# A change to a kernel

A Trainium2 kernel in raw Bass. Each change is traced through the code before it is run; then its result is given, and at the end why.

## The inputs

From the reference program:

~~~python
D_MODEL = 2048
BATCH = 1
SEQ = 512
DEPTH = 1
CHUNK = 64
W_A = D_MODEL // 2
W_B = D_MODEL // 2
D_MIX = W_A + W_B
H_A = 8
D_K = W_A // H_A
D_V = W_A // H_A
CONV_WIDTH = 31
N_IN = 4 * W_A + 3 * W_B
EPS = 1e-6
LB_FLOOR = 1e-30
kernel_name = "hgrn2_conformer_hybrid_trunk"
_drawn_inputs = setup_inputs
def setup_inputs(seed: int = 0) -> dict:
    key = jax.random.key(seed)
    ks = jax.random.split(key, 12)
    f32 = jnp.float32
    x = jax.random.normal(ks[0], (BATCH, SEQ, D_MODEL), f32)
    pre_norm_g = 1.0 + 0.05 * jax.random.normal(ks[1], (DEPTH, D_MODEL), f32)
    post_norm_g = 1.0 + 0.05 * jax.random.normal(ks[2], (DEPTH, D_MODEL), f32)
    w_in = jax.random.normal(ks[3], (DEPTH, D_MODEL, N_IN), f32) * D_MODEL ** -0.5
    lb_logits = 0.5 * jax.random.normal(ks[4], (DEPTH, W_A), f32)
    hg_norm_g = 1.0 + 0.05 * jax.random.normal(ks[5], (DEPTH, D_V), f32)
    dw_kernel = jax.random.normal(ks[6], (DEPTH, CONV_WIDTH, W_B), f32) * CONV_WIDTH ** -0.5
    dw_bias = 0.02 * jax.random.normal(ks[7], (DEPTH, W_B), f32)
    conv_ln_g = 1.0 + 0.05 * jax.random.normal(ks[8], (DEPTH, W_B), f32)
    conv_ln_b = 0.02 * jax.random.normal(ks[9], (DEPTH, W_B), f32)
    w_out = jax.random.normal(ks[10], (DEPTH, D_MIX, D_MODEL), f32) * D_MIX ** -0.5
    return {"x": x, "pre_norm_g": pre_norm_g, "post_norm_g": post_norm_g, "w_in": w_in,
            "lb_logits": lb_logits, "hg_norm_g": hg_norm_g, "dw_kernel": dw_kernel,
            "dw_bias": dw_bias, "conv_ln_g": conv_ln_g, "conv_ln_b": conv_ln_b, "w_out": w_out}
def setup_inputs(seed=0):
    import zlib
    import numpy as np
    out = dict(_drawn_inputs(seed))
    spreads = {}
    factors = {'dw_bias': 3.836, 'conv_ln_g': 2.777, 'conv_ln_b': 7.651}
    for name, (base, spread) in spreads.items():
        noise = np.random.default_rng([zlib.crc32(name.encode()), seed]).standard_normal(out[name].shape)
        drawn = base * np.exp(spread * noise) if base else spread * noise
        out[name] = __import__('jax').numpy.asarray(drawn.astype(out[name].dtype))
    for name, factor in factors.items():
        out[name] = (out[name] * factor).astype(out[name].dtype)
    return out
~~~

## The kernel

This version passes the check below. Parts that the changes do not touch are left out, as marked.

~~~python
from contextlib import ExitStack
import concourse.bass as bass
from concourse import mybir
def build_layer(nc, x, pre_norm_g, post_norm_g, w_in, lb_logits, hg_norm_g, dw_kernel, dw_bias,
                conv_ln_g, conv_ln_b, w_out, out):
    fp32, fp32r, i8 = mybir.dt.float32, mybir.dt.float32r, mybir.dt.int8
    ALU, ACT, AX = mybir.AluOpType, mybir.ActivationFunctionType, mybir.AxisListType
    ds = bass.ds
    P = 128
    _, T, D = x.shape
    W_A = lb_logits.shape[1]
    W_B = dw_bias.shape[1]
    TAPS = dw_kernel.shape[1]
    H = W_A // P
    J = W_B // P
    KT = D // P
    HK = KT // 2
    TT = T // P
    UW = HK * P
    RING = 4
    EPS, LB_FLOOR = 1e-6, 1e-30
    Q_SCALE = float(P) ** -0.5
    LN2_50 = 34.657359027997264
    WARM = 20
    FIRST = (0, 2, 1, 3)
    AHEAD = 2
    HEAD_U = 8
    V_STEPS = [(kind, u) for kind in ("P1", "P2", "P5", "P7", "P6", "P3", "P4") for u in range(KT // 4)]
    UNITS = [("UG", 0, 0), ("UG", 0, 1), ("U", 0, 0), ("U", 0, 1)]
# ... lines 30 to 32 left out
        first, then = (vals_now, conv) if j == 1 else (conv, vals_now)
        UNITS += conv + vals_now if j == J - 1 else [unit for both in zip(first, then) for unit in both]
    N_HEAD = len(UNITS)
    UNIT_AT = {unit: n for n, unit in enumerate(UNITS)}
    SUMMED_IN_PLACE = ("P5", "P6", "P4")
    V_LOADS = [n for n, unit in enumerate(UNITS) if unit[1] not in SUMMED_IN_PLACE]
    V_RAW = {n: r for r, n in enumerate(V_LOADS)}
    NO_RAW = N_HEAD - len(V_LOADS)
    N_OUT = N_HEAD + H * HEAD_U
    CHUNKS = D // 512
    OUT_U = (W_A + W_B) // (2 * P)
    N_FAST = N_OUT + OUT_U
    HU = OUT_U // 2
    STEPS = [("P1", u) for u in range(HU)] + [("C", 0)] + [("P2", u) for u in range(HU)] + [("P5", u) for u in range(HU)]
    for at, kind in enumerate(("P6", "P7", "P3", "P4")):
        STEPS += [(kind, 0), (kind, 1), ("C", at + 1), (kind, 2), (kind, 3)]
    LAST_C = [("C", s) for s in range(5, OUT_U)]
    STEPS += LAST_C
    AT = {step: m for m, step in enumerate(STEPS)}
    N_END = N_FAST + len(STEPS)
    COL_C, COL_1, COL_2 = 512, 1024, 1536
    LOADS = [step for step in STEPS if step[0] not in ("P5", "P6", "P4")]
    RAW = {step: q for q, step in enumerate(LOADS)}
    def load_of(step):
        kind, u = step
        low, high = u, HU + u
        return {"P1": (low, COL_1), "P2": (high, COL_1), "C": (u, COL_C), "P3": (high, COL_2), "P7": (low, COL_2)}[kind]
    def added_to(kind, u):
        return {"P5": (u, COL_1), "P6": (HU + u, COL_2), "P7": (HU + u, COL_2), "P4": (HU + u, COL_1)}[kind]
    SUM_LANDED = {"P5": 16, "P6": 32, "P4": 48}
    SIDE = {step: i for i, step in enumerate([step for step in STEPS if step[0] in ("P5", "P6", "P7", "P3")])}
    SIDES = 3
    SUM_PARTS = ((0, 4), (4, 2), (6, 2))
    SUM_ORDER = [(n, at) for n in range(4) for at in range(3)]
    M_SUM = {done: at + 1 for at, done in enumerate(SUM_ORDER)}
    JOINED = {"c11": 2, "u2": 4, "u4": 5, "c22": 7, "u3": 9, "c12": 11, "c21": 13}
    SUM_OF = {"P7": 0, "P5": 1, "P6": 2, "P3": 3}
    COL_Q, COL_F, COL_V, COL_GA = 0, W_A, 2 * W_A, 3 * W_A
    COL_U, COL_UG, COL_GB = 4 * W_A, 4 * W_A + W_B, 4 * W_A + 2 * W_B
    HEAD_COLS = (COL_F, COL_Q, COL_GB, COL_GA)
    COL_V2 = COL_V + 512
    def v_load_of(kind, u):
        return {"P1": (u, COL_V), "P2": (KT // 4 + u, COL_V), "P7": (u, COL_V), "P3": (KT // 4 + u, COL_V2)}[kind]
    def v_added_to(kind, u):
        return {"P5": (u, COL_V), "P6": (KT // 4 + u, COL_V2), "P4": (KT // 4 + u, COL_V)}[kind]
    V_X, OUT_X = ("P1", "P5", "P6", "P4"), ("P1", "P5", "P7", "P4")
    V_LANDED = {"P5": 16, "P6": 32, "P4": 48}
    V_SIDE = {step: i for i, step in enumerate([step for step in V_STEPS if step[0] in ("P5", "P7", "P6", "P3")])}
    S_LANDED = {"P5": 48, "P7": 48, "P6": 80, "P3": 80}
    S_ADDS_AFTER = {6: ("then", "minus", 16), 8: ("first", "minus", 16),
# ... lines 83 to 86 left out
    ADDS_AFTER = {RING + 1: ("P5", KT // 4 - 1)}
# ... lines 88 to 90 left out
    BSUM_AFTER = 6
    V_JOINED = {"P2": 2, "P5": 4, "P7": 8, "P6": 14, "P3": 16, "P4": 18}
    TAPS_AT = {}
    def share_taps(j, first, counts):
        w = 0
        for s, k in enumerate(counts):
            TAPS_AT.setdefault(first + s, []).append((j, w, w + k))
            w += k
# ... lines 99 to 102 left out
    LEVELS = {0: 64, 1: 32, 4: 4}
    MID_K, MID_Q = 2, 3
    WHOLE = 2
    RUN, GROUP = 8, 32
    GROUPS = P // GROUP
    MID_W = [GROUP - RUN * (i + 1) for i in range(3)]
    MID_AT = [GROUPS * sum(MID_W[:i]) for i in range(4)]
    MID = MID_AT[3]
    NEAR = 3 * P // 2
    NEAR_COPIES = 4
    MID_COPIES = 6
    COPIES = NEAR_COPIES + WHOLE + MID_COPIES + 1
    FOUR_MASK, TWO_MASK, NEAR_MASK = MID, MID + P // 2, MID + P
    HALF = T // 2
    PAIRS = [0, 1, 2] + [H // 2 + q for q in range(J // 2)] + [3]
    MIX_AT = [2 * q + r for q in PAIRS for r in range(2)]
    ctx = ExitStack()
    with ctx:
        def sb(name, shape, dt=fp32):
            return ctx.enter_context(nc.sbuf_tensor(name, shape, dt))
        def sems(names):
            return [ctx.enter_context(nc.semaphore(n)) for n in names.split()]
        h_hi = sb("h_hi", [P, KT * T], fp32r)
        h_lo = sb("h_lo", [P, KT * T], fp32r)
        w_raw = sb("w_raw", [P, RING * UW])
        w_hi = sb("w_hi", [P, RING * UW], fp32r)
# ... lines 129 to 132 left out
        def part(n, k=1):
            return work[:, n * T:(n + k) * T]
# ... lines 135 to 139 left out
        SQ_U = 6
# ... lines 141 to 143 left out
        PADW = TAPS - 1 + T
# ... lines 145 to 147 left out
        V_SUM = {"P5": v_then, "P7": v_first, "P6": v_then, "P3": v_first}
# ... lines 149 to 171 left out
        NPAR = TAPS + 4
        par = sb("par", [P, NPAR * J + 1])
        par3 = par[:, 0:NPAR * J].rearrange("p (n j) -> p n j", j=J)
        HGC = NPAR * J
# ... lines 176 to 184 left out
        EPSB = epsb[:, 0:1]
        near_mask = mask[:, NEAR_MASK:]
        banks = ctx.enter_context(nc.psum_tensor("banks", [P, 8 * 512], fp32))
        def bank(n, k=1):
            return banks[:, n * 512:(n + k) * 512]
        def x_pair(th, k):
            return bank(2 + (k // 2) % 6)[:, (k % 2) * 2 * P:(k % 2 + 1) * 2 * P]
        def h_pair(h, th, k):
            return h[:, (th * KT + k) * 2 * P:(th * KT + k + 1) * 2 * P]
        LV0, LV1, XB, OB, SQB = bank(4), bank(5), bank(6), bank(7), bank(2)
        (gain_in, par_in, res_in, stored) = sems("gain_in par_in res_in stored")
        x_in = sems("x_in0a x_in0b x_in1a x_in1b x_in2 x_in3")
        raw_in = sems("raw_in0 raw_in1 raw_in2 raw_in3")
        (hi_done, lo_done, unit_done, pool_hi) = sems("hi_done lo_done unit_done pool_hi")
        (pool_c, ident_ready, masks_ready, par_t, par_ready, lb_v, lb_s) = sems(
            "pool_c ident_ready masks_ready par_t par_ready lb_v lb_s")
        (gain_t, gain_col, eps_ready, x_ss, x_rst, x_scaled, x_tr, x_hi, x_lo, x_sq, x_ln) = sems(
            "gain_t gain_col eps_ready x_ss x_rst x_scaled x_tr x_hi x_lo x_sq x_ln")
# ... lines 203 to 232 left out
        def cut(t, m, odd):
            return t.rearrange("p (g two m) -> p g two m", two=2, m=m)[:, :, odd, :]
        def mid(t, i, blocks=TT):
            t = t.rearrange("p (c x) -> p c x", c=blocks)[:, :, MID_AT[i]:MID_AT[i + 1]]
            return t.rearrange("p c (g w) -> p c g w", g=GROUPS)
        def after(t, i, blocks=TT):
            return t.rearrange("p (c g x) -> p c g x", c=blocks, g=GROUPS)[:, :, :, RUN * (i + 1):]
        def runs(t, m):
            return t.rearrange("p (g m) -> p g m", m=m)
        def every_block(m, blocks=TT):
            return m.rearrange("p (one t) -> p one t", one=1).broadcast_to([P, blocks, m.shape[1]])
        mix_t = mix[:, :].rearrange("p (m t) -> p m t", t=T)
        EARLY, LATE = slice(0, T // 2), slice(T // 2, T)
        def low(i, k, t):
            return mix_t[:, MIX_AT[i]:MIX_AT[i] + k, t]
        def high(i, k, t):
            return mix_t[:, MIX_AT[KT // 2 + i]:MIX_AT[KT // 2 + i] + k, t]
        def side(kind, u):
            return {"P5": low(2 * u, 2, LATE), "P6": high(2 * u, 2, LATE), "P3": high(2 * u, 2, EARLY),
                    "P7": low(2 * u, 2, EARLY)}[kind]
        def y_parts(tt):
            a = slice(tt % 2 * 512, (tt % 2 + 1) * 512)
            c = slice(tt * 512, (tt + 1) * 512)
            return (y0[:, c], y1[:, c], (pair_c11, pair_c21)[tt // 2][:, a], (pair_c12, pair_c22)[tt // 2][:, a])
        def out_parts(tt):
            return [(a, a + 512) for a in range(0, D - 512 if tt == TT - 1 else D, 512)]
        def run_pairs(m):
            return [(2 * m * r, m * r) for r in range(P // (2 * m))]
        def x_tr_count(th, k):
            return k // 4 + 1 if th == 0 else KT // 4 + k // 4 + 1
        def quarter(h, th, half):
            return h[:, (th * KT + half * HK) * 2 * P:(th * KT + (half + 1) * HK) * 2 * P]
        def tokens(h, kt):
            return h.rearrange("p (two k t) -> p k two t", two=2, k=KT)[:, kt, :, :]
        def both_halves(t):
            return t.rearrange("p (two t) -> p two t", two=2)
        def token_tile(h, kt, tt):
            at = (tt // 2 * KT + kt) * 2 * P + tt % 2 * P
            return h[:, at:at + P]
        def v_block(row, col, n):
            heads = mix[:, col * H // 2 * T:(col + 1) * H // 2 * T].rearrange("p (a c k) -> p c a k", a=H // 2, c=TT)
            return heads[:, 2 * row + n, :, :]
        def by_head(t):
            return t.rearrange("p (a k) -> p a k", k=P)
        def v_raw(kind, u):
            r = V_RAW[UNIT_AT["V", kind, u]] % RING
            return w_raw[:, r * UW:(r + 1) * UW]
        def held(eng, value):
            return value if isinstance(value, int) else eng.to_reg(value)
        def out_rows(s):
            return slice(2 * P * PAIRS[s], 2 * P * (PAIRS[s] + 1))
        @block.sync
        def _(sp):
            def load_unit(n, slot, src, width):
                sp.dma_start(w_raw[:, slot * UW:(slot + 1) * UW].rearrange("p (k c) -> p k c", c=width),
                             src.rearrange("(k p) c -> p k c", p=P)).then_inc(raw_in[slot], 16)
            def in_unit(n, slot, half, col):
                load_unit(n, slot, w_in[0, half * UW:(half + 1) * UW, ds(col, P)], P)
            def first_loads():
                for at, n in enumerate(FIRST):
                    if at == RING - 1:
                        x_load(2)
                        x_load(3)
                    in_unit(n, n, n % 2, (COL_UG, COL_U)[n // 2])
                par_loads()
            def v_rows(block):
                return slice(2 * P * block, 2 * P * (block + 1))
            def conv_load(n):
                if n in V_RAW:
                    r = V_RAW[n]
                    used = V_LOADS[r - RING]
                    sp.wait_ge(raw_in[r % RING], 16 * (r // RING))
                    sp.wait_ge(lo_done, FIRST.index(used) + 1 if used < RING else used + 1)
                    if UNITS[n][0] == "V":
                        block, col = v_load_of(*UNITS[n][1:])
# ... lines 308 to 317 left out
            def x_load(tt):
                if tt < 2:
                    for half in range(2):
                        a, b = half * UW, (half + 1) * UW
                        sp.dma_start(mix[:, tt * D + a:tt * D + b], x[0, tt * P:(tt + 1) * P, a:b]).then_inc(x_in[2 * tt + half], 16)
                else:
                    sp.dma_start(mix[:, tt * D:(tt + 1) * D], x[0, tt * P:(tt + 1) * P, :]).then_inc(x_in[2 + tt], 16)
            def par_loads():
                dwr = dw_kernel[0].rearrange("w (j c) -> (w j) c", c=P)
                R1 = TAPS * J - P
                sp.dma_start(stage[:, 0:P], dwr[0:P, :]).then_inc(par_in, 16)
                sp.dma_start(stage[0:R1, P:2 * P], dwr[P:TAPS * J, :]).then_inc(par_in, 16)
                sp.dma_start(stage[R1:R1 + J, P:2 * P], dw_bias[0].rearrange("(j c) -> j c", c=P)).then_inc(par_in, 16)
                for n, v in enumerate((conv_ln_g, conv_ln_b, lb_logits)):
                    sp.dma_start(stage[n * J:(n + 1) * J, 2 * P:3 * P], v[0].rearrange("(j c) -> j c", c=P)).then_inc(par_in, 16)
                sp.dma_start(stage[3 * J:3 * J + 1, 2 * P:3 * P], hg_norm_g).then_inc(par_in, 16)
# ... lines 334 to 338 left out
            with sp.Fori(0, H) as h:
                for u in range(HEAD_U):
                    n = N_HEAD + HEAD_U * h + u
                    cut_before = held(sp, n - RING + 1)
                    sp.wait_ge(raw_in[u % RING], 16)
                    sp.wait_ge(lo_done, cut_before)
                    in_unit(n, u % RING, u % 2, HEAD_COLS[u // 2] + h * P)
            for s in range(OUT_U):
                n = N_OUT + s
                sp.wait_ge(raw_in[s % RING], 16 * ((n - NO_RAW) // RING))
                sp.wait_ge(lo_done, n - RING + 1)
                load_unit(n, s % RING, w_out[0, out_rows(s), 0:512], 512)
            for q, step in enumerate(LOADS):
                n = N_FAST + q
                sp.wait_ge(raw_in[q % RING], 16 * ((n - NO_RAW) // RING))
                if q < RING:
                    sp.wait_ge(lo_done, n - RING + 1)
# ... lines 356 to 377 left out
        def _(pool):
            g = nc.gpsimd
            count = [0]
            def link(ins):
                count[0] += 1
                ins.then_inc(pool_c, 1)
                pool.wait_ge(pool_c, count[0])
            link(g.memset(ones[:], 1.0))
            link(g.memset(ident[:], 1.0))
# ... lines 387 to 389 left out
            def lo_unit(n, s, r):
                if not (isinstance(n, int) and n < RING):
                    pool.wait_ge(hi_done, n + 1)
                a = slice(s * UW, (s + 1) * UW)
                g.tensor_tensor(w_lo[:, a], w_raw[:, r * UW:(r + 1) * UW], w_hi[:, a].bitcast(fp32), ALU.subtract).then_inc(lo_done, 1)
            def mask_step(n, second):
                if n < 3:
# ... lines 397 to 413 left out
            def v_lo_unit(n, u):
                pool.wait_ge(hi_done, n + 1)
                a = slice(n % RING * UW, (n % RING + 1) * UW)
                g.tensor_tensor(w_lo[:, a], v_bsum[u], w_hi[:, a].bitcast(fp32), ALU.subtract).then_inc(lo_done, 1)
            def v_add_tokens(to, what, landed):
                dst, sem = (v_first, v_first_in) if to == "first" else (v_then, v_then_in)
                src = v_minus if what == "minus" else quarter(
                    h_hi if what.endswith("hi") else h_lo, what.startswith("late"), "high" in what).bitcast(fp32)
                if landed == 16:
                    pool.wait_ge(v_turned, 3 if to == "then" else 2)
                elif landed == 64:
                    pool.wait_ge(v_turned, 4 if to == "then" else 5)
                if landed > 16:
                    pool.wait_ge(sem, landed - 16)
                g.dma_start(dst, src, accum_op=ALU.add).then_inc(sem, 16)
            def v_side_rest(kind, u):
                i = V_SIDE[kind, u]
                pool.wait_ge(v_side_his, i + 1)
                g.tensor_tensor(side_lo[i % SIDES], V_SUM[kind][:, u * T:(u + 1) * T],
                                side_hi[i % SIDES].bitcast(fp32), ALU.subtract).then_inc(v_side_los, 1)
            def v_add_weights(kind, u):
                if kind == "P5":
                    pool.wait_ge(v_in[u], 16)
                else:
                    pool.wait_ge(v_added[u], V_LANDED[kind] - 16)
                if kind == "P6":
                    pool.wait_ge(lo_done, UNIT_AT["V", "P5", u] + 1)
                if kind == "P4":
                    pool.wait_ge(v_third, u + 1)
                    pool.wait_ge(lo_done, UNIT_AT["V", "P6", u] + 1)
                block, col = v_added_to(kind, u)
                g.dma_start(v_bsum[u].rearrange("p (k c) -> p k c", c=512),
                            w_in[0, 2 * P * block:2 * P * (block + 1), ds(col, 512)].rearrange("(k p) c -> p k c", p=P),
                            accum_op=ALU.add).then_inc(v_added[u], 16)
            pool.wait_ge(raw_in[2], 16)
            for half in range(2):
                a = slice(2 * UW + half * UW // 2, 2 * UW + (half + 1) * UW // 2)
                g.tensor_copy(w_hi[:, a], w_raw[:, a]).then_inc(pool_hi, 1)
            for n, ready, done in zip(FIRST[:3], (hi_done, pool_hi, hi_done), (1, 2, 2)):
                pool.wait_ge(ready, done)
                lo_unit(n, n, n)
            for u in range(HU - 1):
                v_add_weights("P5", u)
            for n in range(RING, N_HEAD):
                if n in V_RAW:
                    lo_unit(n, n % RING, V_RAW[n] % RING)
                else:
                    v_lo_unit(n, UNITS[n][2])
                if 6 <= n < 12:
                    link(mask_step(n - 6, False))
                    link(mask_step(n - 6, True))
                if n == 13:
# ... lines 466 to 470 left out
                if n in S_ADDS_AFTER:
                    v_add_tokens(*S_ADDS_AFTER[n])
            with pool.Fori(N_HEAD // RING, N_FAST // RING) as i:
                for s in range(RING):
                    lo_unit(RING * i + s, s, s)
            for n in (N_FAST, N_FAST + 1):
                lo_unit(n, n % RING, n % RING)
            def add_weights(kind, u, landed):
                s, col = added_to(kind, u)
                q = RAW.get((kind, u))
                to = bsum[u] if q is None else w_raw[:, q % RING * UW:(q % RING + 1) * UW]
                g.dma_start(to.rearrange("p (k c) -> p k c", c=512),
                            w_out[0, out_rows(s), ds(col, 512)].rearrange("(k p) c -> p k c", p=P),
                            accum_op=ALU.add).then_inc(landed, 16)
            for u in range(HU):
                pool.wait_ge(first_in[u], 16)
                add_weights("P5", u, added[u])
            for u in range(HU):
                pool.wait_ge(fast_lo, AT["P5", u] - 1)
                pool.wait_ge(added[u], 16)
                add_weights("P6", u, added[u])
            for u in range(HU):
                q = RAW["P7", u]
                pool.wait_ge(raw_in[q % RING], 16 * ((N_FAST - NO_RAW + q) // RING + 1))
                add_weights("P7", u, third_in[u])
            for u in range(HU):
                pool.wait_ge(fast_lo, AT["P6", u] - 1)
                pool.wait_ge(added[u], 32)
                add_weights("P4", u, added[u])
        @block.scalar
        def _(act):
            A = nc.scalar.activation
            def hi_unit(n, slot, q, first=False, squares=None, raw=None, units=1):
                raw = slot if raw is None else raw
                act.wait_ge(raw_in[raw], 16 * (q + 1))
                if squares is not None:
                    act.wait_ge(norm_done, squares)
                if not first:
                    act.wait_ge(unit_done, n - RING + 1)
                a = slice(slot * UW, (slot + 1) * UW)
                A(w_hi[:, a], w_raw[:, raw * UW:(raw + 1) * UW], ACT.Copy).then_inc(hi_done, units)
            def softplus_of_abs(src, tmp, sem, base):
                A(tmp, src, ACT.Abs).then_inc(sem, 1)
                act.wait_ge(sem, base + 1)
                A(tmp, tmp, ACT.Exp, scale=-1.0).then_inc(sem, 1)
                act.wait_ge(sem, base + 2)
                A(tmp, tmp, ACT.Ln, bias=1.0).then_inc(sem, 1)
            nc.scalar.preload_act_table_set("natural_log_exp_and_others")
            act.dma_start(grow, pre_norm_g[0].rearrange("(k c) -> k c", c=P)).then_inc(gain_in, 16)
            def x_root(tt, sums):
                act.wait_ge(x_ss, sums)
                A(rst[:, tt:tt + 1], ssq[:, tt:tt + 1], ACT.Ln, scale=1.0 / D, bias=EPSB).then_inc(x_ln, 1)
                act.wait_ge(x_ln, tt + 1)
                A(rst[:, tt:tt + 1], rst[:, tt:tt + 1], ACT.Exp, scale=-0.5).then_inc(x_rst, 1)
            def x_stats_halves(tt):
                for half in range(2):
                    act.wait_ge(x_in[2 * tt + half], 16)
                    A(gates[:, half * UW:(half + 1) * UW], mix[:, tt * D + half * UW:tt * D + (half + 1) * UW], ACT.Square,
                      accum_out=ssq[:, 4 + 2 * tt + half:5 + 2 * tt + half]).then_inc(x_sq, 1)
                act.wait_ge(x_sq, 2 * tt + 2)
                A(ssq[:, tt:tt + 1], ssq[:, 4 + 2 * tt:5 + 2 * tt], ACT.Identity,
                  bias=ssq[:, 5 + 2 * tt:6 + 2 * tt]).then_inc(x_ss, 1)
                x_root(tt, tt + 1)
            def x_hi_part(th, k):
                act.wait_ge(x_tr, x_tr_count(th, k))
                A(h_pair(h_hi, th, k), x_pair(th, k), ACT.Copy, scale=gcol[:, k:k + 1]).then_inc(x_hi, 1)
            def x_stats_shared(tt):
                for half, a, b in ((0, tt * D, tt * D + UW), (1, tt * D + UW, tt * D + UW + 3 * UW // 4)):
                    act.wait_ge(x_in[2 * tt + half], 16)
                    A(gates[:, half * UW:half * UW + b - a], mix[:, a:b], ACT.Square,
                      accum_out=ssq[:, 4 + 2 * tt + half:5 + 2 * tt + half]).then_inc(x_sq, 1)
                act.wait_ge(x_sq, 2 * tt + 2)
                act.wait_ge(x_bias, 2)
                x_root_biased(tt, ssq[:, 5 + 2 * tt:6 + 2 * tt], ssq[:, 9:10])
            def x_root_biased(tt, part, bias):
                A(rst[:, tt:tt + 1], part, ACT.Ln, scale=1.0 / D, bias=bias).then_inc(x_ln, 1)
                act.wait_ge(x_ln, tt + 1)
                A(rst[:, tt:tt + 1], rst[:, tt:tt + 1], ACT.Exp, scale=-0.5).then_inc(x_rst, 1)
            def x_scale_act(tt, first, end):
                act.wait_ge(x_rst, tt + 1)
                a = mix[:, tt * D + first:tt * D + end]
                A(a, a, ACT.Copy, scale=rst[:, tt:tt + 1]).then_inc(x_scaled_act, 1)
            act.wait_ge(eps_ready, 1)
            x_stats_halves(0)
            x_stats_shared(1)
            hi_unit(0, 0, 0, first=True)
            act.wait_ge(gain_col, 1)
            for k in range(12):
                x_hi_part(0, k)
            hi_unit(1, 1, 0, first=True)
            for k in range(12, KT):
                x_hi_part(0, k)
            act.wait_ge(x_in[4], 16)
            A(gates[:, 0:D], mix[:, 2 * D:3 * D], ACT.Square, accum_out=ssq[:, 2:3]).then_inc(x_ss, 1)
            x_root(2, 2)
            act.wait_ge(x_in[5], 16)
            A(gates[:, 0:UW], mix[:, 3 * D:3 * D + UW], ACT.Square, accum_out=ssq[:, 10:11]).then_inc(x_ss, 1)
            act.wait_ge(pool_hi, 2)
            act.wait_ge(raw_in[3], 16)
            first_half, then_half = slice(3 * UW, 3 * UW + UW // 2), slice(3 * UW + UW // 2, 4 * UW)
            A(w_hi[:, first_half], w_raw[:, first_half], ACT.Copy).then_inc(hi_half, 1)
            A(w_hi[:, then_half], w_raw[:, then_half], ACT.Copy).then_inc(hi_done, 2)
            act.wait_ge(x_ss, 3)
            act.wait_ge(x_bias, 3)
            x_root_biased(3, ssq[:, 10:11], ssq[:, 12:13])
            x_scale_act(3, 0, UW // 2)
            x_scale_act(3, UW // 2, UW)
            for k in range(KT):
                x_hi_part(1, k)
            late_low_hi, late_low_lo = (quarter(h, 1, 0).bitcast(fp32) for h in (h_hi, h_lo))
            act.wait_ge(x_lo, 2 * KT)
            A(v_minus, late_low_lo, ACT.Copy, scale=-1.0).then_inc(v_turned, 1)
            hi_unit(RING, 0, 1)
            act.wait_ge(lb_v, 1)
            A(lbw[:, 0:H], lbw[:, 0:H], ACT.Exp).then_inc(lb_s, 1)
# ... lines 586 to 589 left out
            def v_hi_unit(n, kind, u):
                act.wait_ge(unit_done, n - RING + 1)
                if kind in V_LANDED:
                    act.wait_ge(v_added[u], V_LANDED[kind])
                    src = v_bsum[u]
                else:
                    r = V_RAW[n]
                    act.wait_ge(v_third, u + 1) if kind == "P7" else act.wait_ge(raw_in[r % RING], 16 * (r // RING + 1))
                    src = v_raw(kind, u)
                A(w_hi[:, n % RING * UW:(n % RING + 1) * UW], src, ACT.Copy).then_inc(hi_done, 1)
            def v_side_rounded(kind, u):
                i = V_SIDE[kind, u]
                act.wait_ge(v_then_in if kind in ("P5", "P6") else v_first_in, S_LANDED[kind])
                if i >= SIDES:
                    act.wait_ge(unit_done, UNIT_AT[("V",) + V_STEPS[8 + i - SIDES]] + 1)
                A(side_hi[i % SIDES], V_SUM[kind][:, u * T:(u + 1) * T], ACT.Copy).then_inc(v_side_his, 1)
            def v_turn(s):
                if s == 27:
                    act.wait_ge(v_first_in, 48)
                    act.wait_ge(v_side_los, 4)
                    A(v_then, v_first, ACT.Copy).then_inc(v_turned, 1)
                if s == 36:
                    act.wait_ge(v_then_in, 80)
                    act.wait_ge(v_side_los, 8)
                    A(v_first, v_then, ACT.Copy, scale=-1.0).then_inc(v_turned, 1)
            def v_keep(kind, row, col):
                act.wait_ge(unit_done, UNIT_AT["V", kind, 3] + 1)
                act.wait_ge(v_first_in, 16)
                act.wait_ge(v_then_in, 16)
                for n in range(2):
                    A(v_block(row, col, n), by_head(bank(4 + n)), ACT.Copy).then_inc(v_kept, 1)
# ... lines 621 to 656 left out
            def ln_square(j):
                act.wait_ge(cen_done, J)
                if j >= 2:
                    act.wait_ge(vacc_done, j - 1)
                A((t1, t2)[j % 2], mix[:, (H + j) * T:(H + j + 1) * T], ACT.Square).then_inc(csq_done, 1)
            def ln_rstd():
                act.wait_ge(var_done, 1)
                A(lnr, bank(3), ACT.Ln, scale=1.0 / W_B, bias=EPSB).then_inc(lnr_s, 1)
                act.wait_ge(lnr_s, 1)
                A(lnr, lnr, ACT.Exp, scale=-0.5).then_inc(lnr_s, 1)
# ... lines 667 to 762 left out
            def head_step(h, u, q0, squares=None):
                base = N_HEAD + HEAD_U * h
                hi_unit(base + u + AHEAD, (u + AHEAD) % RING, q0 + (u + AHEAD) // RING,
                        squares=squares if u == SQ_U + 1 else None)
# ... lines 767 to 775 left out
            def head_rest(h, first):
                for u in range(HEAD_U):
                    head_step(h, u, (N_HEAD - NO_RAW) // RING + 2 * h, squares=h)
                    if first and u == 3:
                        ln_rstd()
                    late(h - 1, u, first)
                    if first and u == 0:
                        act.wait_ge(vacc_done, J)
                        A(vacc_parts[0], t3, ACT.Copy).then_inc(vacc_hi, 1)
                    own(h, u, False)
                    if u in (4, 6 if first else 5):
                        ln_tile(h - 1, 0 if u == 4 else 1)
# ... lines 788 to 790 left out
            def mix_hi(at):
                m = MIX_AT[at]
                act.wait_ge(unit_done, N_OUT - 1 if at < HK else N_OUT)
                if m < H:
                    act.wait_ge(head_done, m + 1)
                else:
                    act.wait_ge(ln_v, 7 * (m - H + 1))
                A(tokens(h_hi, at), both_halves(mix[:, m * T:(m + 1) * T]), ACT.Copy).then_inc(mhi_done, 1)
            squares = [0]
            def square(c, tt, y):
                if squares[0]:
                    act.wait_ge(y_sq, squares[0])
                squares[0] += 1
                A(near[:, 0:512], y, ACT.Square, accum_out=ssq[:, tt * CHUNKS + (c - 1) % CHUNKS:tt * CHUNKS + (c - 1) % CHUNKS + 1]).then_inc(y_sq, 1)
            def out_hi(s):
                n = N_OUT + s + AHEAD
                if n < N_FAST:
                    hi_unit(n, n % RING, (n - NO_RAW) // RING)
                else:
                    fast_hi(n - N_FAST)
            def fast_hi(m):
# ... lines 812 to 816 left out
                else:
# ... lines 818 to 820 left out
                    else:
                        act.wait_ge(raw_in[q % RING], 16 * ((N_FAST - NO_RAW + q) // RING + 1))
                    src = w_raw[:, q % RING * UW:(q % RING + 1) * UW]
                act.wait_ge(unit_done, N_FAST + m - RING + 1)
                A(w_hi[:, a], src, ACT.Copy).then_inc(hi_done, 1)
            def side_rounded(kind, u):
                i = SIDE[kind, u]
                act.wait_ge(m_summed, M_SUM[SUM_OF[kind], max(0, u - 1)])
                if i >= SIDES:
                    prev = [step for step in SIDE if SIDE[step] == i - SIDES][0]
                    act.wait_ge(unit_done, N_FAST + AT[prev] + 1)
                A(side_hi[i % SIDES].rearrange("p (k t) -> p k t", k=2), side(kind, u), ACT.Copy).then_inc(side_his, 1)
            def keep(step, pair, b):
                act.wait_ge(unit_done, N_FAST + AT[step] + 1)
                A(pair, bank(b, 2), ACT.Copy).then_inc(kept, 1)
# ... lines 836 to 900 left out
        def _(dve):
            V = nc.vector
# ... lines 903 to 905 left out
            def x_scale_half(tt, half):
                x_scale_part(tt, half * UW, (half + 1) * UW)
            def x_scale_part(tt, first, end):
                dve.wait_ge(x_rst, tt + 1)
                a = mix[:, tt * D + first:tt * D + end]
                V.tensor_scalar(a, a, rst[:, tt:tt + 1], None, ALU.mult).then_inc(x_scaled, 1)
            def x_lo_part(th, k):
                dve.wait_ge(x_hi, KT * th + 2 * (k // 2) + 2)
                V.scalar_tensor_tensor(h_pair(h_lo, th, k), x_pair(th, k), gcol[:, k:k + 1], h_pair(h_hi, th, k).bitcast(fp32),
                                       ALU.mult, ALU.subtract).then_inc(x_lo, 1)
            dve.wait_ge(ident_ready, 1)
# ... lines 917 to 919 left out
            dve.wait_ge(gain_col, 1)
            x_scale_half(0, 0)
            dve.wait_ge(x_sq, 3)
            V.tensor_scalar(ssq[:, 9:10], ssq[:, 6:7], 1.0 / D, EPS, ALU.mult, ALU.add).then_inc(x_bias, 1)
            dve.wait_ge(x_in[3], 16)
            last = mix[:, 2 * D - UW // 4:2 * D]
            V.tensor_tensor_reduce(gates[:, 2 * D - UW // 4:2 * D], last, last, scale=1.0, scalar=0.0,
                                   op0=ALU.mult, op1=ALU.add, accum_out=ssq[:, 8:9]).then_inc(x_part, 1)
            dve.wait_ge(x_part, 1)
            dve.wait_ge(x_bias, 1)
            V.tensor_scalar(ssq[:, 9:10], ssq[:, 8:9], 1.0 / D, ssq[:, 9:10], ALU.mult, ALU.add).then_inc(x_bias, 1)
            x_scale_half(0, 1)
            for quarter_x in range(4):
                x_scale_part(1, quarter_x * UW // 2, (quarter_x + 1) * UW // 2)
            for k in range(KT):
                x_lo_part(0, k)
            x_scale_half(2, 0)
            dve.wait_ge(x_in[5], 16)
            last = mix[:, 3 * D + UW:4 * D]
            V.tensor_tensor_reduce(gates[:, 2 * D - UW:2 * D], last, last, scale=1.0, scalar=0.0,
                                   op0=ALU.mult, op1=ALU.add, accum_out=ssq[:, 11:12]).then_inc(x_part, 1)
            dve.wait_ge(x_part, 2)
            V.tensor_scalar(ssq[:, 12:13], ssq[:, 11:12], 1.0 / D, EPS, ALU.mult, ALU.add).then_inc(x_bias, 1)
            x_scale_half(2, 1)
            dve.wait_ge(hi_done, RING)
            dve.wait_ge(lo_done, RING - 1)
            a = slice((RING - 1) * UW, RING * UW)
            V.tensor_tensor(w_lo[:, a], w_raw[:, a], w_hi[:, a].bitcast(fp32), ALU.subtract).then_inc(lo_done, 1)
            x_scale_half(3, 1)
            for k in range(KT):
# ... lines 950 to 980 left out
            def add_to_sum(j):
                dve.wait_ge(tap_done, TAPS * (j + 1))
                y = bank(2 + j % 2) if j < J - 2 else mix[:, (H + j) * T:(H + j + 1) * T]
                if j == 0:
                    V.tensor_copy(lnr, y).then_inc(ysum_done, 1)
                else:
                    dve.wait_ge(ysum_done, j)
                    V.tensor_tensor(lnr, lnr, y, ALU.add).then_inc(ysum_done, 1)
            def finish_conv(j, r, s):
                a, b = ((11, 17), (17, 23), (23, 27), (27, TAPS))[s]
                conv_taps(j, r, a, b)
                if s == 3:
                    add_to_sum(j)
            def v_third_sum(u):
                r = V_RAW[UNIT_AT["V", "P7", u]]
                dve.wait_ge(raw_in[r % RING], 16 * (r // RING + 1))
                dve.wait_ge(v_added[u], V_LANDED["P6"])
                V.tensor_tensor(v_raw("P7", u), v_bsum[u], v_raw("P7", u), ALU.subtract).then_inc(v_third, 1)
            def v_join(kind, out, pair, joins=0, minus=False, less=False):
                b = 4 if kind in V_X else 6
                dve.wait_ge(unit_done, UNIT_AT["V", kind, 3] + 1)
                if joins:
                    dve.wait_ge(v_joined, joins)
                for n in range(2):
                    product, sofar = by_head(bank(b + n)), v_block(*pair, n)
                    if less:
                        product, sofar = sofar, product
                    V.tensor_tensor(v_block(*out, n), product, sofar, ALU.subtract if minus else ALU.add).then_inc(v_joined, 1)
# ... lines 1009 to 1042 left out
            def centre():
                dve.wait_ge(mean_done, 1)
                for j in range(J):
                    y = mix[:, (H + j) * T:(H + j + 1) * T]
                    V.scalar_tensor_tensor(y, bank(2), -1.0 / W_B, y, ALU.mult, ALU.add).then_inc(cen_done, 1)
            def add_squares(j0, j1):
                for j in range(j0, j1):
                    dve.wait_ge(csq_done, j + 1)
                    sq = (t1, t2)[j % 2]
                    if j:
                        dve.wait_ge(vacc_done, j)
                        V.tensor_tensor(t3, t3, sq, ALU.add).then_inc(vacc_done, 1)
                    else:
                        V.tensor_copy(t3, sq).then_inc(vacc_done, 1)
# ... lines 1057 to 1143 left out
            def level_times(h, a, b, odd, what):
                for n in range(a, b):
                    dve.wait_ge(lev_e, 8 * h + n + 1)
                    if n in LEVELS:
                        m = LEVELS[n]
                        V.tensor_tensor(cut(lev[n], m, odd), cut(lev[n], m, odd), cut(what, m, odd), ALU.mult)
                    elif n == MID_K and not odd:
                        V.tensor_tensor(lev[n], lev[n], what, ALU.mult)
                    elif n == MID_Q and odd:
                        for i in range(3):
                            V.tensor_tensor(mid(lev[n], i), mid(lev[n], i), after(what, i), ALU.mult)
# ... lines 1155 to 1193 left out
            def gate_log(g):
                dve.wait_ge(gate_s, 3 * (g + 1))
                V.scalar_tensor_tensor(t4, sgate, 0.0, t4, ALU.min, ALU.subtract).then_inc(gate_ls, 1)
# ... lines 1197 to 1250 left out
            def head_rest(h, first):
                for u in range(HEAD_U):
                    if first and u == 7:
                        ln_tile(h - 1, 2, first)
                    late(h - 1, u, first)
                    if first and u in (4, 6):
                        ln_tile(h - 1, (u - 4) // 2, first)
                    if not first and u in (4, 5, 6):
                        ln_tile(h - 1, u - 4, first)
                    own(h, u, False)
# ... lines 1261 to 1263 left out
            def mix_lo(at):
                m = MIX_AT[at]
                dve.wait_ge(mhi_done, at + 1)
                V.tensor_tensor(tokens(h_lo, at), both_halves(mix[:, m * T:(m + 1) * T]), tokens(h_hi, at).bitcast(fp32),
                                ALU.subtract).then_inc(mlo_done, 1)
            def take_y(c, tt, y, src):
                V.tensor_tensor(y, src, gates[:, c * 512:(c + 1) * 512], ALU.mult).then_inc(y_taken, 1)
# ... lines 1271 to 1284 left out
            def raw_of(step):
                r = RAW[step] % RING
                return w_raw[:, r * UW:(r + 1) * UW]
            def side_rest(kind, u):
                i = SIDE[kind, u]
                dve.wait_ge(side_his, i + 1)
                V.tensor_tensor(side_lo[i % SIDES].rearrange("p (k t) -> p k t", k=2), side(kind, u),
                                side_hi[i % SIDES].bitcast(fp32).rearrange("p (k t) -> p k t", k=2), ALU.subtract).then_inc(side_los, 1)
            def fast_rest(m):
                kind, u = STEPS[m]
                src = bsum[u] if kind in ("P5", "P6", "P4") else raw_of((kind, u))
                a = slice(m % RING * UW, (m % RING + 1) * UW)
                dve.wait_ge(hi_done, N_FAST + m + 1)
                V.tensor_tensor(w_lo[:, a], src, w_hi[:, a].bitcast(fp32), ALU.subtract).then_inc(fast_lo, 1)
            def join(step, out, b, pair, joins=0, op=ALU.add):
                dve.wait_ge(unit_done, N_FAST + AT[step] + 1)
                if joins:
                    dve.wait_ge(joined, joins)
                for n in range(2):
                    a = slice(n * 512, (n + 1) * 512)
                    V.tensor_tensor(out[:, a], bank(b + n), pair[:, a], op).then_inc(joined, 1)
            def gain(c, pair, sq):
                dve.wait_ge(y_sq, sq)
                dve.wait_ge(gain_in, 32)
                for n in range(2):
                    a = slice(n * 512, (n + 1) * 512)
                    take_y(c, n, pair[:, a], pair[:, a])
# ... lines 1312 to 1378 left out
                    ins.then_inc(y_out, 1)
        @block.tensor
        def _(pe):
            mm = nc.tensor.matmul
            pe.wait_ge(ident_ready, 1)
            def keep_warm(n):
                for _ in range(n):
                    mm(OB[:, 3 * P:], ident[:, :], ident[:, :], start=True, stop=True)
            keep_warm(WARM // 2)
            pe.wait_ge(gain_in, 16)
            nc.tensor.transpose(bank(0)[:, 0:KT], grow, ident[0:KT, 0:KT]).then_inc(gain_t, 1)
            keep_warm(WARM // 2)
            SCALED = ((0, 0), (0, HK), (1, 0), (1, 4), (1, HK), (1, 12), (2, 0), (2, HK), (3, HK))
            def x_transposes(th, tt, k0, k1, mark):
                for k in range(k0, k1):
                    if tt == 3 and k in (0, 4):
                        pe.wait_ge(x_scaled_act, k // 4 + 1)
                    elif (tt, k) in SCALED:
                        pe.wait_ge(x_scaled, SCALED.index((tt, k)) + 1)
                    ins = nc.tensor.transpose(x_pair(th, k)[:, (tt % 2) * P:(tt % 2 + 1) * P],
                                              mix[:, tt * D + k * P:tt * D + (k + 1) * P], ident[:, :])
                    if mark and k % 4 == 3:
                        ins.then_inc(x_tr, 1)
            def half_products(n, th, part, k0, k1):
                b, half = n // 2, n % 2
                v = slice(th * T // 2, (th + 1) * T // 2)
                for k in range(k0, k1):
                    kt = half * HK + k
                    w = (w_lo if part == 2 else w_hi)[:, n * UW + k * P:n * UW + (k + 1) * P]
                    h = h_pair(h_lo if part == 1 else h_hi, th, kt)
                    if n < 2:
                        if part == 0:
                            pe.wait_ge(x_hi, KT * th + kt + 1)
                        if part == 1:
                            pe.wait_ge(x_lo, KT * th + kt + 1)
                    ins = mm(bank(b)[:, v], w, h, start=part == 0 and kt == 0, stop=part == 2 and kt == KT - 1)
                return ins
            pe.wait_ge(gain_col, 1)
            x_transposes(0, 0, 0, 12, False)
            x_transposes(0, 1, 0, HK, True)
            pe.wait_ge(hi_done, 1)
            half_products(0, 0, 0, 0, 1)
            x_transposes(0, 1, HK, HK + 2, True)
            half_products(0, 0, 0, 1, 2)
            x_transposes(0, 1, HK + 2, 12, True)
            half_products(0, 0, 0, 2, 4)
            pe.wait_ge(pool_hi, 1)
            half_products(2, 0, 0, 0, 4)
            pe.wait_ge(x_lo, 2)
            x_transposes(0, 0, 12, 14, False)
            x_transposes(0, 1, 12, 14, True)
            half_products(0, 0, 0, 4, 6)
            pe.wait_ge(pool_hi, 2)
            half_products(2, 0, 0, 4, 6)
            pe.wait_ge(x_lo, 4)
            x_transposes(0, 0, 14, KT, False)
            x_transposes(0, 1, 14, KT, True)
            half_products(0, 0, 0, 6, HK)
            half_products(2, 0, 0, 6, HK)
            for k in range(HK):
                for n in (0, 2):
                    half_products(n, 0, 1, k, k + 1)
            pe.wait_ge(lo_done, 1)
            half_products(0, 0, 2, 0, HK)
            pe.wait_ge(hi_done, 2)
            half_products(1, 0, 0, 0, HK)
            half_products(1, 0, 1, 0, HK)
            for n in (2, 1):
                pe.wait_ge(lo_done, FIRST.index(n) + 1)
                half_products(n, 0, 2, 0, HK)
            x_transposes(1, 2, 0, HK, False)
            pe.wait_ge(hi_half, 1)
            half_products(3, 0, 0, 0, 4)
            pe.wait_ge(hi_done, RING)
            half_products(3, 0, 0, 4, HK)
            x_transposes(1, 2, HK, 12, False)
            x_transposes(1, 3, 0, 4, True)
            half_products(3, 0, 1, 0, 4)
            half_products(3, 0, 1, 4, HK)
            x_transposes(1, 3, 4, HK, True)
            pe.wait_ge(lo_done, RING)
            half_products(3, 0, 2, 0, HK)
            x_transposes(1, 3, HK, 12, True)
            for n in range(RING):
                half_products(n, 1, 0, 0, HK)
                if n == 0:
                    pe.wait_ge(x_lo, KT + 4)
                    x_transposes(1, 2, 12, KT, False)
                    x_transposes(1, 3, 12, KT, True)
                half_products(n, 1, 1, 0, HK)
                half_products(n, 1, 2, 0, HK).then_inc(unit_done, 1)
                if n == 1:
                    pe.wait_ge(par_in, 16 * 7)
# ... lines 1472 to 1476 left out
            def project(n, slot, half, b):
                pe.wait_ge(lo_done, n + 1)
                for k in range(HK):
                    kt = half * HK + k
                    wh = w_hi[:, slot * UW + k * P:slot * UW + (k + 1) * P]
                    wl = w_lo[:, slot * UW + k * P:slot * UW + (k + 1) * P]
                    hh, hl, o = tokens(h_hi, kt), tokens(h_lo, kt), both_halves(bank(b))
                    mm(o, wh, hh, start=kt == 0, stop=False)
                    mm(o, wh, hl, start=False, stop=False)
                    ins = mm(o, wl, hh, start=False, stop=kt == KT - 1)
                ins.then_inc(unit_done, 1)
            def value_products(kind, u, n):
                pe.wait_ge(lo_done, n + 1)
                if (kind, u) in V_SIDE:
                    pe.wait_ge(v_side_los, V_SIDE[kind, u] + 1)
                if u == 0 and kind == "P5":
                    pe.wait_ge(v_kept, 4)
                if u == 0 and kind in ("P7", "P6", "P3", "P4"):
                    pe.wait_ge(v_joined, V_JOINED[{"P7": "P2", "P6": "P5", "P3": "P7", "P4": "P6"}[kind]])
                block_products(kind, u, n % RING, V_SIDE, V_X)
# ... lines 1497 to 1521 left out
            def column_sums(to, parts):
                mm(to, ones_r[:, :], parts[0], start=True, stop=False)
                return mm(to, ones_r[:, :], parts[1], start=False, stop=True)
# ... lines 1525 to 1605 left out
            def out_products(slot_n, s, tt, first, last):
                for k in range(2):
                    ah, al = token_tile(h_hi, 2 * s + k, tt), token_tile(h_lo, 2 * s + k, tt)
                    w = slice(slot_n * UW + k * 512, slot_n * UW + (k + 1) * 512)
                    o = bank(tt)
                    mm(o, ah, w_hi[:, w], start=first and k == 0, stop=False)
                    mm(o, ah, w_lo[:, w], start=False, stop=False)
                    ins = mm(o, al, w_hi[:, w], start=False, stop=last and k == 1)
                return ins
# ... lines 1615 to 1655 left out
_INS = ["x", "pre_norm_g", "post_norm_g", "w_in", "lb_logits", "hg_norm_g", "dw_kernel", "dw_bias",
        "conv_ln_g", "conv_ln_b", "w_out"]
def kernel(**inputs):
# ... lines 1659 to 1663 left out
    for name in _INS:
        a = np.ascontiguousarray(inputs[name])
        arrays[f"in_{name}"] = a
        args.append(nc.dram_tensor(f"in_{name}", a.shape, mybir.dt.from_np(a.dtype), kind="ExternalInput").ap())
    shape = inputs["x"].shape
    args.append(nc.dram_tensor("out_y", shape, mybir.dt.float32, kind="ExternalOutput").ap())
# ... lines 1670 to 1673 left out
~~~

## The check

Each version is built for the chip and then run in the instruction-level simulator with its race detector on. The run must end, and the outputs must be finite and agree with the reference within bounds. A version can fail by a data race, a semaphore race, a deadlock, NaN or inf, wrong values, a read of memory that it has not written, or a refusal by the build. The simulator fills memory that was never written with NaN and refuses most reads of bytes that still belong to an earlier tile.

## Change 1, to the kernel above

~~~diff
--- before.py
+++ after.py
@@ -259,7 +259,7 @@
         def run_pairs(m):
             return [(2 * m * r, m * r) for r in range(P // (2 * m))]
         def x_tr_count(th, k):
-            return k // 4 + 1 if th == 0 else KT // 4 + k // 4 + 1
+            return (k // 4 + 2 if k > 1 else 1) if th == 0 else KT // 4 + k // 4 + 2
         def quarter(h, th, half):
             return h[:, (th * KT + half * HK) * 2 * P:(th * KT + (half + 1) * HK) * 2 * P]
         def tokens(h, kt):
@@ -445,12 +445,16 @@
                 g.dma_start(v_bsum[u].rearrange("p (k c) -> p k c", c=512),
                             w_in[0, 2 * P * block:2 * P * (block + 1), ds(col, 512)].rearrange("(k p) c -> p k c", p=P),
                             accum_op=ALU.add).then_inc(v_added[u], 16)
+            pool.wait_ge(raw_in[0], 16)
+            pool.wait_ge(x_scaled, 5)
+            g.tensor_copy(w_hi[:, UW // 2:UW], w_raw[:, UW // 2:UW]).then_inc(pool_hi, 1)
             pool.wait_ge(raw_in[2], 16)
             for half in range(2):
                 a = slice(2 * UW + half * UW // 2, 2 * UW + (half + 1) * UW // 2)
                 g.tensor_copy(w_hi[:, a], w_raw[:, a]).then_inc(pool_hi, 1)
-            for n, ready, done in zip(FIRST[:3], (hi_done, pool_hi, hi_done), (1, 2, 2)):
-                pool.wait_ge(ready, done)
+            pool.wait_ge(pool_hi, 3)
+            for n, done in zip(FIRST[:3], (1, 1, 2)):
+                pool.wait_ge(hi_done, done)
                 lo_unit(n, n, n)
             for u in range(HU - 1):
                 v_add_weights("P5", u)
@@ -553,7 +557,8 @@
             act.wait_ge(eps_ready, 1)
             x_stats_halves(0)
             x_stats_shared(1)
-            hi_unit(0, 0, 0, first=True)
+            act.wait_ge(raw_in[0], 16)
+            A(w_hi[:, 0:UW // 2], w_raw[:, 0:UW // 2], ACT.Copy).then_inc(hi_done, 1)
             act.wait_ge(gain_col, 1)
             for k in range(12):
                 x_hi_part(0, k)
@@ -565,7 +570,7 @@
             x_root(2, 2)
             act.wait_ge(x_in[5], 16)
             A(gates[:, 0:UW], mix[:, 3 * D:3 * D + UW], ACT.Square, accum_out=ssq[:, 10:11]).then_inc(x_ss, 1)
-            act.wait_ge(pool_hi, 2)
+            act.wait_ge(pool_hi, 3)
             act.wait_ge(raw_in[3], 16)
             first_half, then_half = slice(3 * UW, 3 * UW + UW // 2), slice(3 * UW + UW // 2, 4 * UW)
             A(w_hi[:, first_half], w_raw[:, first_half], ACT.Copy).then_inc(hi_half, 1)
@@ -929,8 +934,8 @@
             dve.wait_ge(x_bias, 1)
             V.tensor_scalar(ssq[:, 9:10], ssq[:, 8:9], 1.0 / D, ssq[:, 9:10], ALU.mult, ALU.add).then_inc(x_bias, 1)
             x_scale_half(0, 1)
-            for quarter_x in range(4):
-                x_scale_part(1, quarter_x * UW // 2, (quarter_x + 1) * UW // 2)
+            for a, b in ((0, 256), (256, 512), (512, 1024), (1024, 1536), (1536, 2048)):
+                x_scale_part(1, a, b)
             for k in range(KT):
                 x_lo_part(0, k)
             x_scale_half(2, 0)
@@ -1388,7 +1393,7 @@
             pe.wait_ge(gain_in, 16)
             nc.tensor.transpose(bank(0)[:, 0:KT], grow, ident[0:KT, 0:KT]).then_inc(gain_t, 1)
             keep_warm(WARM // 2)
-            SCALED = ((0, 0), (0, HK), (1, 0), (1, 4), (1, HK), (1, 12), (2, 0), (2, HK), (3, HK))
+            SCALED = ((0, 0), (0, HK), (1, 0), (1, 2), (1, 4), (1, HK), (1, 12), (2, 0), (2, HK), (3, HK))
             def x_transposes(th, tt, k0, k1, mark):
                 for k in range(k0, k1):
                     if tt == 3 and k in (0, 4):
@@ -1397,7 +1402,7 @@
                         pe.wait_ge(x_scaled, SCALED.index((tt, k)) + 1)
                     ins = nc.tensor.transpose(x_pair(th, k)[:, (tt % 2) * P:(tt % 2 + 1) * P],
                                               mix[:, tt * D + k * P:tt * D + (k + 1) * P], ident[:, :])
-                    if mark and k % 4 == 3:
+                    if mark and (k % 4 == 3 or (th, k) == (0, 1)):
                         ins.then_inc(x_tr, 1)
             def half_products(n, th, part, k0, k1):
                 b, half = n // 2, n % 2
@@ -1422,13 +1427,13 @@
             half_products(0, 0, 0, 1, 2)
             x_transposes(0, 1, HK + 2, 12, True)
             half_products(0, 0, 0, 2, 4)
-            pe.wait_ge(pool_hi, 1)
+            pe.wait_ge(pool_hi, 2)
             half_products(2, 0, 0, 0, 4)
             pe.wait_ge(x_lo, 2)
             x_transposes(0, 0, 12, 14, False)
             x_transposes(0, 1, 12, 14, True)
             half_products(0, 0, 0, 4, 6)
-            pe.wait_ge(pool_hi, 2)
+            pe.wait_ge(pool_hi, 3)
             half_products(2, 0, 0, 4, 6)
             pe.wait_ge(x_lo, 4)
             x_transposes(0, 0, 14, KT, False)
~~~

### Trace

1. The hunks in order:
   - `x_tr_count`: new thresholds for the ACT wait on `x_tr` in `x_hi_part`.
   - Pool: new waits `raw_in[0]` 16 and `x_scaled` 5, a copy into `w_hi[:, UW // 2:UW]` with a `pool_hi` increment, a wait `pool_hi` 3, and new `done` values for the `lo_unit` loop.
   - ACT: `hi_unit(0, ...)` becomes a copy of `w_hi[:, 0:UW // 2]`.
   - ACT: the `pool_hi` wait before unit 3 goes from 2 to 3.
   - DVE: token tile 1 is scaled in five parts instead of four.
   - PE: `SCALED` gains `(1, 2)`.
   - PE: an extra `x_tr` increment at `(th, k) == (0, 1)`.
   - PE: the `pool_hi` waits go from 1 and 2 to 2 and 3.

2. `x_tr`. Marked calls are those with `mark` True.
   - For th=0 they are `x_transposes(0, 1, ...)` over k 0..7, 8..9, 10..11, 12..13 and 14..15. Increments fall at k=1, 3, 7, 11, 15, giving values 1, 2, 3, 4, 5.
   - For th=1 the marked calls are tt=3, with increments at k=3, 7, 11, 15, giving 6, 7, 8, 9. The extra test needs th=0, so k=1 adds none there.
   - The new function gives 1 for k=0 and 1, 2 for k=2 and 3, then 3, 4, 5 for k=4, 8, 12. For th=1 it gives 4+0+2=6 at k=0 and 4+3+2=9 at k=15.
   - All values match. The only printed wait on `x_tr` is the one in `x_hi_part`.

3. PSUM under the earlier ACT start. Does ACT now read a bank that PE is still writing?
   - `x_pair` is `bank(2 + (k // 2) % 6)`. So k=0 and 1 share bank 2, and k=2 and 3 use bank 3.
   - The tt=0 transposes of k 0..11 are issued before the tt=1 ones. By the Trainium skill's TensorE page, MATMULs (a PE transpose is one) complete in program order, so `x_tr` at 1 means both token tiles of k=0 and 1 have landed.
   - PE then writes bank 3 while ACT reads bank 2. ACT reaches bank 3 only at `x_tr` 2, after k=3.
   - PE returns to bank 2 at k=12, behind `pe.wait_ge(x_lo, 2)`. It returns to bank 3 at k=14, behind `x_lo` 4.
   - DVE enters bank 2 only at `x_hi` 2, when ACT has finished both k. No two engines share a bank.

4. `x_scaled`.
   - DVE increments: `x_scale_half(0, 0)` 1, `x_scale_half(0, 1)` 2, columns 0:256 3, 256:512 4, 512:1024 5, 1024:1536 6, 1536:2048 7. Then come tile 2's halves, 8 and 9, and `x_scale_half(3, 1)` 10.
   - PE waits index+1: `(1, 0)` 3, `(1, 2)` 4, `(1, 4)` 5, `(1, HK)` 6, `(1, 12)` 7, `(2, 0)` 8, `(2, HK)` 9, `(3, HK)` 10.
   - Column k*128 for k=2, 4, 8, 12 is 256, 512, 1024, 1536, exactly the part starts. k=3 needs columns 384:512, which value 4 covers.
   - The five parts tile 0:2048 with no overlap, so each column is scaled once.

5. Who writes unit 0's `w_hi` before PE reads it? UW = 8*128 = 1024, so ACT's half covers k=0..3 and Pool's covers k=4..7.
   - After `hi_done` 1, PE runs k=0, then 1, then 2 and 3: all in ACT's half.
   - `half_products(0, 0, 0, 4, 6)` comes after `pe.wait_ge(pool_hi, 2)` and `half_products(0, 0, 0, 6, HK)` after 3. Pool's unit 0 copy is its first `pool_hi` increment, so either value implies it.
   - Can the second Pool copy signal before the first? Each Q7 core finishes its share of one instruction before starting the next, and an instruction completes only when all eight have. The first therefore completes no later than the second.
   - `half_products(2, 0, 0, 0, 4)` needs the second copy: wait 2. `half_products(2, 0, 0, 4, 6)` needs the third: wait 3. Both are shifted correctly.

6. Pool's `lo_unit` loop, where the waits were rearranged.
   - `lo_unit(0, 0, 0)` reads the whole of `w_hi` slot 0. ACT's half is covered by `hi_done` 1 and Pool's own half by `pool_hi` 3, so the same-engine read has a real semaphore wait. `w_raw` is covered by `raw_in[0]` 16.
   - `lo_unit(2, 2, 2)` needs both unit 2 copies: `pool_hi` 3.
   - `lo_unit(1, 1, 1)` waits `hi_done` 2, which `hi_unit(1, ...)` supplies.
   - `lo_done` still rises in the order 0, 2, 1, so `FIRST.index(...) + 1` holds.

7. `hi_done` totals: ACT half 1, unit 1 2, `then_half` adds 2 for 4. `RING` is 4, so the waits on 4 in PE and DVE still fit. ACT's `pool_hi` 3 makes that 4 cover both unit 2 copies, as 2 did before.

8. Reuse of slot 0. Can the next `w_raw` load overwrite what Pool is copying?
   - The printed part of `conv_load` waits `lo_done` for the unit last held there, which for unit 0 is 1. That comes from `lo_unit(0)`, after Pool's copy completed. So `raw_in[0]` cannot pass 16 before Pool's wait on it.
   - `w_hi` slot 0 is rewritten by `hi_unit(RING, 0, 1)`, behind `unit_done` 1, which follows PE's wait on `lo_done`. ACT's and Pool's first writes are disjoint column ranges.

9. Does Pool's wait on `x_scaled` 5 close a cycle?
   - DVE's printed path to 5 takes `ident_ready`, `gain_col`, `x_sq`, `x_in`, `x_part`, `x_bias` and `x_rst`. ACT issues both stats blocks and their `x_rst` before it reaches its `pool_hi` wait. They need `eps_ready` and `x_bias`, not the new Pool copy.
   - PE's part is the gain transpose, before any `pool_hi` wait. `ident_ready` is waited on by PE before that; its setting line and DVE's lines 917 to 919 are left out, but the setup stands ahead of the new copy on Pool.
   - PE then waits for `pool_hi` 2 while DVE advances without needing it. `raw_in[0]` and `raw_in[2]` belong to SP's first two weight loads. No cycle appears.

10. Operand legality. The new Pool copy goes from fp32 SBUF to fp32r SBUF over 128 partitions, starting at byte 2048 of the slot. It has the form already used for unit 2, and no PSUM is touched. Each changed semaphore keeps one incrementing engine: `x_tr` PE, `x_scaled` DVE, `pool_hi` Pool.

11. Weighing. Every renumbered count matches its increments, and no printed line breaks under the change. The riskiest new access is PE's read of unit 0's k=4..7 written by Pool, closed by `pe.wait_ge(pool_hi, 2)` ahead of `half_products(0, 0, 0, 4, 6)`. What remains is a left-out line that might wait on a renumbered count. The forecast is a pass.

Verdict before the run: it passes the check (chance of passing: 91 in 100).

### Result

The version passed the check. It also gave the right result on a Trainium2 chip.

## Why change 1 passed

A near version failed with a data race:

~~~text
RaceCondition: Single-core race (core 0)
READ(w_hi) without proper synchronization with prior op WRITE(w_hi) which is Pool instruction #10, but this READ is only synchronized with Pool instructions through #9.
Prior Instruction I-432 :  PL TensorCopy wait:S[x_scaled]>=5 out=[dt.float32r@w_hi_set+512:[[4096, 128], [1, 512]]] in=[dt.float32@w_raw_set+512:[[4096, 128], [1, 512]]]  update:S[pool_hi]++1
Current Instruction I-437 :  PL TensorTensor wait:S[hi_done]>=1 out=[dt.float32r@w_lo_set:[[4096, 128], [1, 1024]]] in=[dt.float32@w_raw_set:[[4096, 128], [1, 1024]], dt.float32@w_hi_set:[[4096, 128], [1, 1024]]] op=AluOpType.subtract  update:S[lo_done]++1
~~~

From that version to this one:

~~~diff
--- before.py
+++ after.py
@@ -453,6 +453,7 @@
                 a = slice(2 * UW + half * UW // 2, 2 * UW + (half + 1) * UW // 2)
                 g.tensor_copy(w_hi[:, a], w_raw[:, a]).then_inc(pool_hi, 1)
-            for n, ready, done in zip(FIRST[:3], (hi_done, pool_hi, hi_done), (1, 3, 2)):
-                pool.wait_ge(ready, done)
+            pool.wait_ge(pool_hi, 3)
+            for n, done in zip(FIRST[:3], (1, 1, 2)):
+                pool.wait_ge(hi_done, done)
                 lo_unit(n, n, n)
             for u in range(HU - 1):
~~~

The easiest place to break is `lo_unit(0, 0, 0)`. Before the change ACT wrote all of `w_hi` slot 0, so `hi_done` 1 covered the whole operand. Now ACT writes `w_hi[:, 0:UW // 2]`, and Pool itself writes columns 512 to 1023. `hi_done` 1 therefore covers only half of what the subtract reads.

The added `pool.wait_ge(pool_hi, 3)` stands before the loop, after all three Pool copies. It covers unit 0's half and both halves of unit 2.

In the near version the `pool_hi` 3 wait came only with the second trip, n=2. Its first subtract waited on `hi_done` 1 alone. The message names exactly that pair: I-432, Pool's `TensorCopy` at `w_hi_set+512`, and I-437, the `TensorTensor` reading 1024 columns of `w_hi`, synchronized through Pool instruction #9 but not #10.

The rule that decides is the one behind the message: a Pool read of bytes an earlier Pool instruction wrote needs a semaphore wait or an explicit drain, and queue order does not count. The Trainium skill's GPSIMD page asks for such a wait where a different core wrote the partitions. Here both operands cover the same 128 partitions, so the message is stricter than that page. Whether the near version goes wrong on a chip: not run.

The trace in hindsight. The forecast was right. Step 6 decided it: it noticed that the read of Pool's own half "has a real semaphore wait", the line the near version lacked on the first trip. Step 11 instead ranked PE's read of k=4..7 as riskiest; that read is closed by `pe.wait_ge(pool_hi, 2)`, but the near run failed at Pool's own read. Recounted, `x_tr` runs 1 to 9, `x_scaled` 1 to 10 and `pool_hi` 1 to 3, each matching its waits. Step 9 leaned on left-out lines around `ident_ready` and DVE's start, and step 8 on the printed part of `conv_load`; the pass settles both doubts for this run.

To carry over. When part of a buffer's writing moves to the engine that later reads it, check that a wait that covers that engine's own write or an explicit drain stands before the first such read, since the old semaphore now covers only the remaining part.
